# A change to a kernel

A Trainium2 kernel in Tile. Each change is traced through the code before it is run; then its result is given, and at the end why.

## The inputs

From the reference program:

~~~python
D_MODEL = 1024
BATCH = 1
SEQ = 256
DEPTH = 1
HEAD_DIM = 64
MIX_WIDTH = D_MODEL
WIDTH_A = MIX_WIDTH // 2
WIDTH_B = MIX_WIDTH - WIDTH_A
N_HEADS_A = WIDTH_A // HEAD_DIM
DIFF_V_DIM = 2 * HEAD_DIM
N_HEADS_B = WIDTH_B // DIFF_V_DIM
DILATED_PATTERNS = ((128, 1), (512, 4), (2048, 16))
D_FF = 2816
CONV_WIDTH = 3
NUM_BUCKETS = 32
MAX_DISTANCE = 2048
N_BIAS_HEADS = N_HEADS_A + N_HEADS_B
Q_BLOCK = 128
EPS = 1e-6
NEG = -1e30
PROJ_WIDTH = 3 * WIDTH_A + 2 * N_HEADS_B * 2 * HEAD_DIM + WIDTH_B
CTX_LEN = 256
GRID_W = 64
MIX_WIDTH_2 = D_MODEL
HY_WIDTH = MIX_WIDTH_2 // 2
HG_WIDTH = MIX_WIDTH_2 - HY_WIDTH
HG_HEADS = 4
HG_HEAD_DIM = HG_WIDTH // HG_HEADS
HY_ORDER = 2
HY_SHORT = 3
HY_BANDS = 16
HY_POS_DIM = 2 * HY_BANDS + 1
HY_FILTER_HIDDEN = 64
HY_DECAY_TARGET = 1e-2
HY_FAST_DECAY = 0.3
HY_SLOW_DECAY = 1.5
HY_WINDOW_SHIFT = 0.05
CHUNK = 64
N_EXPERTS = 16
CAPACITY_FACTOR = 2
EXPERT_FF = 2 * D_MODEL
IN_COLS = 3 * HY_WIDTH + 5 * HG_WIDTH
def setup_inputs(seed=0):
    out = dict(first_inputs(seed))
    for name, value in second_inputs(seed + 1).items():
        if name != "x":
            out[name + "_2"] = value
    return out
def setup_inputs(seed=0):
    import zlib
    import numpy as np
    out = dict(_drawn_inputs(seed))
    spreads = {}
    factors = {'norm1_g': 3.06,
     'q_norm_a': 7.298,
     'k_norm_a': 8.0,
     'q_norm_b': 6.647,
     'k_norm_b': 6.339,
     'lambda_k1': 7.873,
     'lambda_q2': 8.0,
     'lambda_k2': 8.0,
     'conv_b': 4.768,
     'ctx_2': 8.0,
     'c_ctx_2': 8.0,
     'ada_b_2': 3.243,
     'norm1_g_2': 3.586,
     'hy_conv_b_2': 8.0,
     'hy_freq1_2': 8.0,
     'hy_freq2_2': 8.0,
     'hy_norm_g_2': 6.25,
     'hg_lb_2': 8.0,
     'hg_norm_g_2': 8.0,
     'norm2_g_2': 6.467}
    for name, (base, spread) in spreads.items():
        noise = np.random.default_rng([zlib.crc32(name.encode()), seed]).standard_normal(out[name].shape)
        drawn = base * np.exp(spread * noise) if base else spread * noise
        out[name] = __import__('jax').numpy.asarray(drawn.astype(out[name].dtype))
    for name, factor in factors.items():
        out[name] = (out[name] * factor).astype(out[name].dtype)
    return out
~~~

## The kernel

This version passes the check below. Parts that the changes do not touch are left out, as marked.

~~~python
import math
from contextlib import ExitStack
import numpy as np
import concourse.bass as bass
import concourse.tile as tile
from concourse import mybir
F32 = mybir.dt.float32
F32R = mybir.dt.float32r
U8 = mybir.dt.uint8
I32 = mybir.dt.int32
AF = mybir.ActivationFunctionType
OP = mybir.AluOpType
PSUM = bass.MemoryType.PSUM
DRAM = bass.MemoryType.DRAM
D = 1024
S = 256
KT = D // 128
F1 = 2816
NE = 16
CAP = 32
FE = 2048
EPS = 1e-6
_VECS = [
# ... lines 24 to 28 left out
_HALF = ["q_norm_a", "k_norm_a", "q_norm_b", "k_norm_b"]
_PAD = ["lambda_q1", "lambda_k1", "lambda_q2", "lambda_k2",
        "hy_pos_b1_2", "hy_freq1_2", "hy_pos_b2_2", "hy_freq2_2"]
_VOFF = {}
# ... lines 33 to 36 left out
NV = _o
_BIG = ["x", "ctx_2", "w_ada", "w_in", "w_out", "w_up", "w_down", "ada_w_2", "w_in_2", "w_out_2",
        "router_w_2", "exp_w1_2", "exp_w3_2", "exp_w2_2", "rel_bias", "hy_pos_w1_2", "hy_pos_w2_2",
        "hy_pos_w3_2", "b_ada", "ada_b_2", "final_g_2"]
def _pack_vectors(inputs):
    cols = []
    for n, w in _VECS:
        cols.append(np.ascontiguousarray(inputs[n]).reshape(w, 128))
    for n in _HALF:
        v = np.ascontiguousarray(inputs[n]).reshape(64)
        cols.append(np.concatenate([v, v]).reshape(1, 128))
    for n in _PAD:
        v = np.ascontiguousarray(inputs[n]).reshape(64)
        cols.append(np.concatenate([v, np.zeros(64, np.float32)]).reshape(1, 128))
    return np.ascontiguousarray(np.concatenate(cols, axis=0).T)
def _constants():
    f32 = np.float32
# ... lines 54 to 66 left out
    iota = np.tile(np.arange(1, CAP + 1, dtype=f32)[None], (128, 1))
# ... lines 68 to 74 left out
    L = S
# ... lines 76 to 106 left out
def host_arrays(inputs):
    arrays = {"k_vecs": _pack_vectors(inputs)}
    for n in _BIG:
        a = np.ascontiguousarray(inputs[n])
        arrays[n] = a
    arrays.update(_constants())
    return {"in_" + k: v for k, v in arrays.items()}
def drive(main, *sides):
    done = [0] * len(sides)
    for i, f in enumerate(main):
        f()
        for j, (g, m) in enumerate(sides):
            while done[j] * len(main) < m * (i + 1):
                next(g, None)
                done[j] += 1
class Prog:
    NRAW, NW, NMB = 7, 14, 7
    def __init__(self, tc, A, out, es, dbg=None):
        self.tc, self.nc, self.A, self.out = tc, tc.nc, A, out
        self.dbg = dbg or (lambda name, ap: None)
        self.keep = es.enter_context(tc.tile_pool(name="keep", bufs=1))
        self.ring = es.enter_context(tc.tile_pool(name="ring", bufs=1))
        self.ps = es.enter_context(tc.tile_pool(name="ps", bufs=1, space=PSUM))
        self.dr = es.enter_context(tc.tile_pool(name="dr", bufs=1, space=DRAM))
        self.nl = 0
        self.sin = None
        self.pool_share = 3
    def raw(self, name="raw"):
        return self.ring.tile([128, 1024], F32, name=name, tag="raw", bufs=self.NRAW)
    def w(self, name):
        return self.cross.tile([128, 512], F32R, name=name, tag="w", bufs=self.NW)
    def hx(self, name, dt=F32):
        return self.cross.tile([128, 1024], dt, name=name, tag="hx", bufs=8)
    def cx(self, name, dt=F32):
        return self.cross.tile([128, 1024], dt, name=name, tag="cx", bufs=3)
    def s4(self, name, dt=F32):
        return self.sb.tile([128, 1024], dt, name=name, tag="s4", bufs=self.NS4)
    def s2(self, name, dt=F32, tag="s2"):
        return self.sb.tile([128, 512], dt, name=name, tag=tag, bufs=self.NS2[tag])
    def n2(self, name, dt=F32):
        return self.nb.tile([128, 512], dt, name=name, tag="n2", bufs=self.NN2)
    def s1(self, name, tag="s1"):
        return self.sb.tile([128, 256], F32, name=name, tag=tag, bufs=self.NS1[tag])
    def tiny(self, name, n):
        return self.nb.tile([128, n], F32, name=name, tag=name, bufs=2)
    def yx(self, name, dt=F32):
        return self.keep.tile([128, 1024], dt, name=name, tag="yx", bufs=4)
    def bank(self, tag, name, bufs=1):
        return self.ps.tile([128, 512], F32, name=name, tag=tag, bufs=bufs)
    def mm(self, name="mm"):
        return self.bank("mm", name, 2)
    def pj(self, name="pj"):
        return self.bank("pj", name, 2)
    def acc(self, name):
        return [self.bank(f"b{i}", name) for i in range(4)]
    def sub(self, l, x, r, eng=None):
        if eng is None:
            self.nl += 1
            eng = self.nc.gpsimd if self.nl % self.pool_share == 0 else self.nc.vector
        eng.tensor_tensor(out=l, in0=x, in1=r.bitcast(F32), op=OP.subtract)
    def split(self, x, r, l, eng=None):
        self.nc.scalar.activation(r, x, AF.Copy)
        self.sub(l, x, r, eng)
    def split_w(self, x):
        k = x.shape[1]
        r, l = (self.w(n).rearrange("p (k c) -> p k c", k=k) for n in ("wr", "wl"))
        self.split(x, r, l)
        return r, l
    def load_k8(self, w, c0):
        out = []
        for i in range(2):
            r3 = self.raw().rearrange("p (k c) -> p k c", k=4)
            self.nc.sync.dma_start(out=r3, in_=w.rearrange("(k p) c -> p k c", p=128)[:, 4 * i:4 * i + 4, c0:c0 + 256])
            out.append(r3)
        return out
    def proj_T(self, w, c0, hn, ps):
        mm = self.nc.tensor.matmul
        raws = self.load_k8(w, c0)
        for m in range(2):
            for i in range(2):
                wr, wl = self.split_w(raws[i][:, :, m * 128:m * 128 + 128])
                for j in range(4):
                    k = 4 * i + j
                    xr, xl = hn[k]
                    mm(ps[:, m, :], wr[:, j, :], xr, start=k == 0, stop=False)
                    mm(ps[:, m, :], wr[:, j, :], xl, start=False, stop=False)
                    mm(ps[:, m, :], wl[:, j, :], xr, start=False, stop=k == KT - 1)
    def proj_R(self, w, c0, hn, ps):
        mm = self.nc.tensor.matmul
        raws = self.load_k8(w, c0)
        ws = [self.split_w(raws[i // 2][:, 2 * (i % 2):2 * (i % 2) + 2, :]) for i in range(4)]
        for t in range(2):
            sl = slice(t * 128, t * 128 + 128)
            for k in range(KT):
                (wr, wl), j = ws[k // 2], k % 2
                xr, xl = hn[k]
                mm(ps[:, t, :], xr[:, sl], wr[:, j, :], start=k == 0, stop=False)
                mm(ps[:, t, :], xr[:, sl], wl[:, j, :], start=False, stop=False)
                mm(ps[:, t, :], xl[:, sl], wr[:, j, :], start=False, stop=k == KT - 1)
# ... lines 206 to 212 left out
        def mms(c, kk, part):
            wr, wl = part
            sl = slice(c % 4 * 128, c % 4 * 128 + 128)
            xr, xl = xs[kk]
            o = acc[c // 2][:, c % 2 * 256:c % 2 * 256 + 256]
            nc.tensor.matmul(o, wr[:, 0, sl], xr, start=first and kk == 0 and c % 2 == 0, stop=False)
            nc.tensor.matmul(o, wr[:, 0, sl], xl, start=False, stop=False)
            nc.tensor.matmul(o, wl[:, 0, sl], xr, start=False, stop=last and kk == 1 and c % 2 == 1)
# ... lines 221 to 232 left out
    def rsqrt_cols(self, x):
        v = self.nc.vector
        n = x.shape[1]
        y, a = self.tiny("ry", n), self.tiny("ra", n)
        v.tensor_scalar(y.bitcast(I32), x.bitcast(I32), 1, None, op0=OP.arith_shift_right)
        v.tensor_scalar(y.bitcast(I32), y.bitcast(I32), -1.0, float(0x5F3759DF), op0=OP.mult, op1=OP.add)
        for _ in range(3):
            v.scalar_tensor_tensor(a, y, -0.5, x, op0=OP.mult, op1=OP.mult)
            v.tensor_mul(a, a, y)
            v.scalar_tensor_tensor(y, a, 1.5, y, op0=OP.add, op1=OP.mult)
        return y
    def rsqrt(self, ms, y, a):
        nc = self.nc
        if self.sin is not None:
            with self.tc.issue_after(self.sin.ins):
                nc.scalar.preload_act_table_set("natural_log_exp_and_others")
                nc.scalar.activation(y, ms, AF.Ln, bias=self.eps)
            self.sin = None
        else:
            nc.scalar.activation(y, ms, AF.Ln, bias=self.eps)
        nc.scalar.activation(y, y, AF.Exp, scale=-0.5)
        nc.vector.scalar_tensor_tensor(a, ms, EPS, y, op0=OP.add, op1=OP.mult)
        nc.vector.scalar_tensor_tensor(a, a, -0.5, y, op0=OP.mult, op1=OP.mult)
        nc.vector.scalar_tensor_tensor(y, a, 1.5, y, op0=OP.add, op1=OP.mult)
        return y
    def squares(self, b, ms):
        nc = self.nc
        sq = self.n2("sq")
        nc.scalar.activation(sq, self.h[:, 2 * b:2 * b + 2, :].rearrange("p a b -> p (a b)"), AF.Square)
        if b < 3:
            nc.gpsimd.tensor_tensor(out=sq[:, :256], in0=sq[:, :256], in1=sq[:, 256:], op=OP.add)
        for j in range(1 if b < 3 else 2):
            nc.tensor.matmul(ms[:, :256], self.oD, sq[:, j * 256:j * 256 + 256], start=b == 0, stop=b == 3 and j == 1)
    def residual(self, acc, gate, logits=None):
        nc = self.nc
        ms = self.mm("ms")
        for b in range(4):
            for j in range(2):
                c = 2 * b + j
                nc.vector.scalar_tensor_tensor(self.h[:, c, :], acc[b][:, j * 256:j * 256 + 256], gate[:, c:c + 1],
                                               self.h[:, c, :], op0=OP.mult, op1=OP.add)
            self.squares(b, ms)
            if logits:
                for c in (2 * b, 2 * b + 1):
                    nc.tensor.matmul(logits[1][:NE, :S], logits[0][:, c, :], self.h[:, c, :], start=c == 0, stop=c == KT - 1)
        return ms
    def normed(self, ms, then=None):
        rs = self.n2("rs")
        self.rsqrt(ms[:, :256], rs[:, :256], rs[:, 256:])
        if then:
            then(rs[:, :256])
        for b in range(4):
            x = self.n2("xs").rearrange("p (a b) -> p a b", a=2)
            self.nc.vector.tensor_tensor(out=x, in0=self.h[:, 2 * b:2 * b + 2, :],
                                         in1=rs[:, None, :256].to_broadcast([128, 2, 256]), op=OP.mult)
            yield x
    def modulate(self, xs, a, b):
        nc = self.nc
        hn = []
        for p, x in enumerate(xs):
            if p % 2 == 0:
                r, l = self.hx("hr", F32R), self.hx("hl", F32R)
            o = p % 2 * 512
            for j in range(2):
                k = 2 * p + j
                sl = slice(o + j * 256, o + j * 256 + 256)
                nc.scalar.activation(r[:, sl], x[:, j, :], AF.Identity, bias=b[:, k:k + 1], scale=a[:, k:k + 1])
                nc.vector.tensor_scalar(x[:, j, :], x[:, j, :], a[:, k:k + 1], b[:, k:k + 1], op0=OP.mult, op1=OP.add)
                hn.append((r[:, sl], l[:, sl]))
            self.sub(l[:, o:o + 512], x.rearrange("p a b -> p (a b)"), r[:, o:o + 512],
                     nc.vector if p == 0 else nc.gpsimd)
        return hn
    def norm_part(self, of, gain, dst, i, extra=None, ps=None):
        nc = self.nc
        o, y, a = self.n2("no"), self.n2("rsy"), self.n2("rsa")
        nc.scalar.activation(o, of, AF.Square)
        ms = ps or self.bank("b2", "nms")
        nc.tensor.matmul(ms, self.o128, o, start=True, stop=True)
        y = self.rsqrt(ms, y, a)
        nc.vector.scalar_tensor_tensor(o, of, gain, y, op0=OP.mult, op1=OP.mult)
        if extra is not None:
            nc.vector.tensor_tensor(out=o, in0=o, in1=extra, op=OP.mult)
        r, l = (x[:, 512 * i:512 * i + 512] for x in dst)
        self.split(o, r, l, nc.vector)
        return [(r[:, j * 256:j * 256 + 256], l[:, j * 256:j * 256 + 256]) for j in range(2)]
    def ada(self, w, stat, bias, c0, n, cols):
        nc = self.nc
        ps = self.bank("b1", "ada")
        for k in range(KT):
            for i in range(n // 2):
                raw = self.raw()
                nc.sync.dma_start(out=raw, in_=w[k * 128:k * 128 + 128, c0 + i * 1024:c0 + i * 1024 + 1024])
                for g in range(2):
                    q = 32 * (2 * i + g)
                    nc.tensor.matmul(ps[q:q + 32, :], stat[:, k, :], raw[:, g * 512:g * 512 + 512],
                                     start=k == 0, stop=k == KT - 1)
            if k < KT - 1:
                yield
        self.ada_cols(ps, "b1", bias, c0, n, cols)
        yield
    def ada_cols(self, ps, tag, bias, c0, n, cols):
        nc = self.nc
        rows = self.n2("arow")[:32 * n]
        nc.vector.tensor_copy(rows, ps[:32 * n])
        tp = self.bank(tag, "adat", 2 if tag == "mm" else 1).rearrange("p (j r) -> p j r", j=4)
        for j in range(4):
            nc.tensor.transpose(tp[:, j, :32 * n], rows[:, j * 128:j * 128 + 128], self.ident[:32 * n, :32 * n])
        o = c0 // 128
        v4 = lambda x: x.rearrange("p (g j) -> p g j", g=n)
        for i, c in enumerate(cols):
            src = tp[:, :, :32 * n].rearrange("p j (g r) -> p g j r", g=n)[:, :, :, 16 * i]
            nc.vector.tensor_tensor(out=v4(c[:, o:o + 4 * n]), in0=src, in1=v4(self.v(bias, o, 4 * n)), op=OP.add)
    def ada_v(self, w, act, bias, c0, cols):
        nc = self.nc
        a = self.sb.tile([128, 1024], F32, name="adav", tag="adav", bufs=2)
        for k in range(KT):
            raw = self.raw()
            nc.sync.dma_start(out=raw, in_=w[k * 128:k * 128 + 128, c0:c0 + 1024])
            if k:
                nc.vector.scalar_tensor_tensor(a, raw, act[:, k:k + 1], a, op0=OP.mult, op1=OP.add)
            else:
                nc.vector.tensor_scalar(a, raw, act[:, 0:1], None, op0=OP.mult)
            if k < KT - 1:
                yield
        ps = self.mm("ada")
        for g in range(2):
            nc.tensor.matmul(ps[32 * g:32 * g + 32, :], self.one[:, :32], a[:, g * 512:g * 512 + 512],
                             start=True, stop=True)
        yield
        self.ada_cols(ps, "mm", bias, c0, 2, [cols])
        yield
    def silu_rep(self, cols, name):
        nc = self.nc
        n = len(cols)
        st = self.mid.tile([128, KT, 32], F32, name=name)
        acts = []
        for i, c in enumerate(cols):
            a = self.mid.tile([128, KT], F32, name=f"{name}c{i}")
            acts.append(a)
            nc.scalar.activation(a, c, AF.Silu)
            w = 32 // n
            nc.vector.tensor_copy(st[:, :, i * w:(i + 1) * w], a[:, :, None].to_broadcast([128, KT, w]))
        return st, acts[0]
    def scale_cols(self, g, sc, name):
        o = self.keep.tile([128, 8], F32, name=name)
        self.nc.vector.scalar_tensor_tensor(o, sc, 1.0, g, op0=OP.add, op1=OP.mult)
        return o
    def adas(self):
        A = self.A
        w1, w2 = A["in_w_ada"][0], A["in_ada_w_2"][0]
        yield from self.ada(w2, self.st2, "ada_b_2", 0, 4, [self.mod2, self.mod2c])
        yield from self.ada(w1, self.st1, "b_ada", 2048, 4, [self.mod1])
        yield from self.ada(w1, self.st1, "b_ada", 4096, 2, [self.mod1])
        yield from self.ada_v(w1, self.act1, "b_ada", 5120, self.mod1)
        for i in range(2, 6):
            yield from self.ada_v(w2, self.act2, "ada_b_2", i * 1024, self.mod2)
    def v(self, name, i=0, n=None):
        o = _VOFF[name] + i
        return self.vec[:, o:o + (n or 1)]
    def consts(self):
        nc, A, keep, cross = self.nc, self.A, self.keep, self.cross
        self.vec = keep.tile([128, NV], F32, name="vec")
        nc.sync.dma_start(out=self.vec, in_=A["in_k_vecs"])
        self.h = keep.tile([128, KT, S], F32, name="h")
        self.ident = keep.tile([128, 128], F32, name="ident")
        self.eps = keep.tile([128, 1], F32, name="eps")
        nc.vector.memset(self.eps, EPS)
        self.oD = keep.tile([128, 128], F32, name="oD")
        nc.vector.memset(self.oD, 1.0 / D)
        self.o128 = self.mid.tile([128, 128], F32, name="o128")
        nc.vector.memset(self.o128, 1.0 / 128)
        self.one = self.mid.tile([128, 128], F32, name="one")
        nc.vector.memset(self.one, 1.0)
        self.st1, self.act1 = self.silu_rep([self.v("c", 0, 8)], "st1")
        self.st2, self.act2 = self.silu_rep([self.v("c_2", 0, 8), self.v("c_ctx_2", 0, 8)], "st2")
        self.mod1 = keep.tile([128, 48], F32, name="mod1")
        self.mod2 = keep.tile([128, 48], F32, name="mod2")
        self.mod2c = keep.tile([128, 16], F32, name="mod2c")
        self.zT = self.s1("zT")
        nc.sync.dma_start(out=self.zT, in_=A["in_k_c2"][:, :256])
        self.w12 = self.s1("w12")
        nc.gpsimd.memset(self.w12, 0.0)
        nc.sync.dma_start(out=self.w12[0:33, 0:64], in_=A["in_hy_pos_w1_2"][0])
        nc.sync.dma_start(out=self.w12[0:64, 128:192], in_=A["in_hy_pos_w2_2"][0])
        self.w3 = [self.s4("w3") for _ in range(2)]
        for i in range(2):
            nc.gpsimd.memset(self.w3[i][64:128], 0.0)
        nc.sync.dma_start(out=self.ident, in_=A["in_k_c1"][:, :128])
        self.xrow = [self.hx("xrow") for _ in range(2)]
        for t in range(2):
            nc.sync.dma_start(out=self.xrow[t], in_=A["in_x"][0, t * 128:t * 128 + 128, :])
        for i in range(2):
            nc.sync.dma_start(out=self.w3[i][0:64], in_=A["in_hy_pos_w3_2"][0, :, i * 1024:i * 1024 + 1024])
        self.bd = self.sb.tile([128, 128], F32, name="bd")
        nc.sync.dma_start(out=self.bd, in_=A["in_k_c1"][:, 128:256])
    def consts_2(self):
        nc, A = self.nc, self.A
        self.win = self.s4("win")
        nc.sync.dma_start(out=self.win, in_=A["in_k_c2"][:, 256:1280])
    def consts_3(self):
        nc, A, cross = self.nc, self.A, self.cross
        self.lnc = self.sb.tile([128, 512], F32, name="lnc")
        nc.sync.dma_start(out=self.lnc, in_=A["in_k_c1"][:, 256:768])
    def dft(self):
        c2 = self.s4("c2")
        self.nc.sync.dma_start(out=c2, in_=self.A["in_k_c2"][:, 1280:])
        self.fc = c2[:, :512].rearrange("p (t c) -> p t c", t=2)
        self.fs = c2[:, 512:].rearrange("p (t c) -> p t c", t=2)
    def late_consts(self):
        nc, A, cross = self.nc, self.A, self.cross
        self.masks = self.mid.tile([128, 7, 128], U8, name="masks")
        mf = self.s4("mf")[:, :896]
        nc.sync.dma_start(out=mf, in_=A["in_k_masks"])
        nc.vector.tensor_copy(self.masks.rearrange("p a b -> p (a b)"), mf)
        self.zero = self.mid.tile([128, 256], F32, name="zero")
        nc.vector.memset(self.zero, 0.0)
        a0, a1 = self.v("hg_lb_2", 0, 8), self.v("hg_lb_2", 8, 8)
# ... lines 450 to 459 left out
        self.lb = self.mid.tile([128, 8], F32, name="lb")
        nc.vector.tensor_mul(self.lb, e0, e1)
        self.olb = self.mid.tile([128, 8], F32, name="olb")
        nc.vector.tensor_scalar(self.olb, self.lb, -1.0, 1.0, op0=OP.mult, op1=OP.add)
    def rel_bias_rows(self):
        nc, A = self.nc, self.A
        oh = self.s2("oh", tag="bias")[:32]
        nc.sync.dma_start(out=oh, in_=A["in_k_bucket"])
        rb = self.mid.tile([32, 12], F32, name="rb")
        nc.sync.dma_start(out=rb, in_=A["in_rel_bias"])
        ps = self.mm("rbps")
        nc.tensor.matmul(ps[:12, :], rb, oh, start=True, stop=True)
        sbt = self.s2("rbs", tag="bias")
        nc.vector.tensor_copy(sbt[:12], ps[:12])
        self.bias_d = self.dr.tile([12, 512], F32, name="bias_d")
        nc.sync.dma_start(out=self.bias_d, in_=sbt[:12])
    def x_in(self):
        nc = self.nc
        ms = self.bank("b0", "ms0")
        for b in range(4):
# ... lines 480 to 484 left out
            if b % 2:
                nc.scalar.activation(self.h[:, 2 * b:2 * b + 2, :], ps, AF.Copy)
            else:
                nc.vector.tensor_copy(self.h[:, 2 * b:2 * b + 2, :], ps)
# ... lines 489 to 493 left out
        nc.vector.tensor_scalar(a, ps, b, fr, op0=OP.add, op1=OP.mult)
# ... lines 495 to 506 left out
    def filters(self):
# ... lines 508 to 545 left out
        self.finv = self.mid.tile([128, 2, 4], F32, name="finv")
# ... lines 547 to 554 left out
        for o in range(2):
# ... lines 556 to 559 left out
            for f in range(2):
                fsl = slice(f * 128, f * 128 + 128)
                for m, src, dst in ((self.fc, sm, self.fA), (self.fs, df, self.fB)):
                    ps = self.bank("b0" if src is sm else "b3", "fsp")
                    for t in range(2):
                        nc.tensor.matmul(ps, m[:, t, fsl], src[:, t, :], start=t == 0, stop=t == 1)
                    nc.scalar.activation(dst[f][:, o, :], ps, AF.Copy)
            ps = self.bank("b0", "fny")
            for t in range(2):
# ... lines 569 to 571 left out
    def bias_tile(self, h):
        d = self.bias_d
        t = self.s2("bias", tag="bias")
        self.nc.sync.dma_start(out=t.rearrange("p (a b) -> p a b", a=2),
                               in_=bass.AP(tensor=d.tensor, offset=d.offset + 512 * h + 128,
                                           ap=[[1, 128], [-128, 2], [1, 256]]))
        return t
    def qk_norm(self, ps, gain, out, is_q):
        nc = self.nc
        pf = ps.rearrange("p a b -> p (a b)")
        x, y, a = (self.n2(n) for n in ("sq", "rsy", "rsa"))
        nc.scalar.activation(x, pf, AF.Square)
        ms = self.bank("b2", "qms")
        nc.tensor.matmul(ms, self.bd, x, start=True, stop=True)
        y = self.rsqrt(ms, y, a)
        if is_q:
            nc.vector.tensor_mul(x, pf, y)
            for e in range(2):
                pp = slice(64 * e, 64 * e + 64)
                o = out[pp, e::2, :].rearrange("p h (t q) -> p h t q", t=2)[:, :, :, ::-1]
                nc.scalar.activation(o, x[pp].rearrange("p (h t q) -> p h t q", h=2, t=2), AF.Copy)
        else:
            nc.vector.scalar_tensor_tensor(out.rearrange("p a b -> p (a b)"), pf, gain, y, op0=OP.mult, op1=OP.mult)
    def softmax_unit(self, qz, kT, bias, gain=None, prev=None):
        nc = self.nc
        ps = self.mm("sc")
# ... lines 598 to 601 left out
        for t in range(2):
            sl = slice(t * 256, t * 256 + 256)
            nc.vector.tensor_tensor_reduce(s[:, sl], ps[:, sl], bias[:, sl], -0.125, 3e38, OP.add, OP.min,
                                           mn[:, t:t + 1])
        for t in range(2):
            sl = slice(t * 256, t * 256 + 256)
            nc.scalar.activation(s[:, sl], s[:, sl], AF.Exp, bias=mn[:, t:t + 1], scale=-1.0,
                                 accum_out=sm[:, t:t + 1])
        nc.vector.reciprocal(ri, sm)
# ... lines 611 to 619 left out
    def probs_T(self, p):
        nc = self.nc
        pT = self.mm("pT").rearrange("p (a b) -> p a b", a=2)
        for t in range(2):
            for kt in range(2):
                cs = t * 256 + kt * 128
                nc.tensor.transpose(pT[:, kt, t * 128:t * 128 + 128], p[:, cs:cs + 128], self.ident)
        o = self.s2("pTs", tag="pT").rearrange("p (a b) -> p a b", a=2)
        v4 = lambda x: x.rearrange("p a (t q) -> p a t q", t=2)
        nc.scalar.activation(v4(o)[:, :, :, ::-1], v4(pT), AF.Copy)
        return o
    def attn_start(self):
        nc = self.nc
        self.qz, self.kT, self.V = {}, {}, {}
        self.gq = self.mid.tile([128, 2], F32, name="gq")
        for i, x in enumerate("ab"):
            nc.vector.tensor_mul(self.gq[:, i:i + 1], self.v("q_norm_" + x), self.v("k_norm_" + x))
        self.oT = []
    def attn_proj(self, s):
# ... lines 639 to 653 left out
        def vv(i):
            if i == 0:
                self.V[s] = self.s4("va").rearrange("p (t c) -> p t c", t=2)
            ps = self.pj("v").rearrange("p (t c) -> p t c", t=2)
            self.proj_R(w, base + 1024 + i * 256, self.hn, ps)
            self.late = nc.scalar.activation(self.V[s][:, :, i * 256:i * 256 + 256], ps, AF.Copy)
        return [lambda: qk(0, 1), lambda: qk(0, 0), lambda: vv(0),
                lambda: qk(1, 1), lambda: qk(1, 0), lambda: vv(1)]
    def attn_A(self):
# ... lines 663 to 665 left out
        for h in range(9):
            nxt = None
            if h < 8:
                bias = self.bias_tile(h)
                nc.gpsimd.tensor_tensor(out=bias, in0=bias, in1=self.lnc, op=OP.add)
                nxt = self.softmax_unit(self.qz[0, h // 4][:, h % 4, :], self.kT[0][:, h // 2, :], bias)
            if prev is not None:
                g = h - 1
# ... lines 674 to 687 left out
    def attn_B(self):
# ... lines 689 to 697 left out
        nlam = self.mid.tile([128, 1], F32, name="nlam")
# ... lines 699 to 701 left out
        sg = self.mid.tile([128, 1], F32, name="sg")
# ... lines 703 to 705 left out
        for u in range(9):
            nxt = None
            if u < 8:
                h, e = divmod(u, 2)
                if e == 0:
                    bias = self.bias_tile(8 + h)
                nxt = self.softmax_unit(self.qz[1, h // 2][:, 2 * (h % 2) + e, :], self.kT[1][:, h, :], bias,
                                        nlam if e else None, prev if e else None)
            if u and u % 2 == 0:
# ... lines 715 to 725 left out
    def out_proj(self, w, xs, gate, order=(0, 1, 2, 3), logits=None):
        acc = self.acc("wo")
        for n, i in enumerate(order):
            self.down(w, 2 * i, xs[2 * i:2 * i + 2], acc, n == 0, n == 3)
        return self.residual(acc, gate, logits)
    def ffn(self):
        nc = self.nc
        wu, wd = self.A["in_w_up"][0], self.A["in_w_down"][0]
        acc = self.acc("dn")
        us, xs = {}, {}
        def up(i, half):
            ps = self.pj("up").rearrange("p (a b) -> p a b", a=2)
            self.proj_T(wu, half * F1 + i * 256, self.hn, ps)
            u = self.s2("u").rearrange("p (a b) -> p a b", a=2)
            for m in range(2):
                ch = half * 22 + 2 * i + m
                nc.scalar.activation(u[:, m, :], ps[:, m, :], AF.Identity, bias=self.v("conv_b", ch),
                                     scale=self.v("conv_w", 44 + ch))
                nc.vector.scalar_tensor_tensor(u[:, m, 1:], ps[:, m, :S - 1], self.v("conv_w", ch), u[:, m, 1:],
                                               op0=OP.mult, op1=OP.add)
                nc.vector.scalar_tensor_tensor(u[:, m, :S - 1], ps[:, m, 1:], self.v("conv_w", 88 + ch),
                                               u[:, m, :S - 1], op0=OP.mult, op1=OP.add)
            us[half] = u.rearrange("p a b -> p (a b)")
            if half:
                self.last_silu = nc.scalar.activation(us[1], us[1], AF.Silu)
                nc.gpsimd.tensor_tensor(out=us[0], in0=us[0], in1=us[1], op=OP.mult)
                r, l = self.s2("ar", F32R), self.s2("al", F32R)
                self.split(us[0], r, l, nc.vector)
                xs[i] = [(r[:, j * 256:j * 256 + 256], l[:, j * 256:j * 256 + 256]) for j in range(2)]
        def dn(i):
            self.down(wd, 2 * i, xs.pop(i), acc, i == 0, i == 10)
        steps = []
        for i in range(12):
            if i < 11:
                steps += [lambda i=i: up(i, 0), lambda i=i: up(i, 1)]
            if i:
                steps.append(lambda i=i: dn(i - 1))
        return steps, acc
    def gates_from(self, ps, d, i, f, k):
        nc = self.nc
        sg = self.n2("sgm").rearrange("p (a b) -> p a b", a=2)
        nc.scalar.activation(sg, ps, AF.Sigmoid)
        for j in range(2):
            h = 4 * d + 2 * i + j
            nc.vector.tensor_scalar(f[:, 2 * i + j, :], sg[:, j, :], self.olb[:, h:h + 1], self.lb[:, h:h + 1],
                                    op0=OP.mult, op1=OP.add)
        nc.vector.tensor_scalar(k[:, 2 * i:2 * i + 2, :], f[:, 2 * i:2 * i + 2, :], -1.0, 1.0,
                                op0=OP.mult, op1=OP.add)
    v4 = staticmethod(lambda x: x.rearrange("p (h t) -> p h t", h=4))
    def hg_z(self, x, d, i, f, k):
        ps = self.pj("z").rearrange("p (a b) -> p a b", a=2)
        self.proj_T(self.A["in_w_in_2"][0], 2560 + 512 * d + 256 * i, x, ps)
        self.gates_from(ps, d, i, f, k)
    def hg_v(self, x, i, v):
        ps = self.pj("i").rearrange("p (t c) -> p t c", t=2)
        self.proj_R(self.A["in_w_in_2"][0], 2048 + 256 * i, x, ps)
        self.nc.scalar.activation(v[:, :, i * 256:i * 256 + 256], ps, AF.Copy, scale=128.0 ** -0.5)
    def context(self):
        nc, A, v4 = self.nc, self.A, self.v4
# ... lines 785 to 789 left out
        for t in range(2):
            ss = self.tiny("ss", 2)
            for h in range(2):
                junk = self.n2("nj")
                nc.scalar.activation(junk, cx[t][:, h * 512:h * 512 + 512], AF.Square, accum_out=ss[:, h:h + 1])
            m = self.tiny("ms1", 1)
# ... lines 796 to 800 left out
        for p in range(4):
# ... lines 802 to 804 left out
            o = p % 2 * 512
            x = self.n2("xs").rearrange("p (a b) -> p a b", a=2)
            for j in range(2):
                k = 2 * p + j
                sl = slice(o + j * 256, o + j * 256 + 256)
                for t in range(2):
                    nc.tensor.transpose(ps[:, j, t * 128:t * 128 + 128], cx[t][:, k * 128:k * 128 + 128], self.ident)
                nc.scalar.activation(r[:, sl], ps[:, j, :], AF.Identity, bias=b1x[:, k:k + 1], scale=g1x[:, k:k + 1])
                nc.vector.tensor_scalar(x[:, j, :], ps[:, j, :], g1x[:, k:k + 1], b1x[:, k:k + 1],
                                        op0=OP.mult, op1=OP.add)
# ... lines 815 to 817 left out
        V = self.cx("vc").rearrange("p (t c) -> p t c", t=2)
# ... lines 819 to 822 left out
        for d in range(2):
# ... lines 824 to 836 left out
            for t in range(2):
                ps = self.mm("kr")
                for h in range(4):
                    nc.tensor.transpose(ps[:, h * 128:h * 128 + 128], kc[:, h, t * 128:t * 128 + 128], self.ident)
                o = self.n2("krs")
                nc.scalar.activation(o, ps, AF.Copy)
                kr.append(o)
            st = self.mm("st")
# ... lines 845 to 848 left out
            so = self.mid.tile([128, 512], F32, name=f"S{d}")
# ... lines 850 to 852 left out
    def mix_proj(self):
# ... lines 854 to 856 left out
        def hyena_in(j, i):
# ... lines 858 to 862 left out
            for m in range(2):
# ... lines 864 to 866 left out
                p4 = ps[:, m, :].rearrange("p (r c) -> p r c", r=4)
                nc.scalar.activation(o, ps[:, m, :], AF.Identity, bias=self.v("hy_conv_b_2", ch),
                                     scale=self.v("hy_conv_w_2", 12 + ch))
                nc.vector.scalar_tensor_tensor(o4[:, :, 1:], p4[:, :, :63], self.v("hy_conv_w_2", ch),
# ... lines 871 to 873 left out
        def z(d, i):
            if i == 0:
                self.F[d], self.K[d] = v4(self.s4("fl")), v4(self.s4("kl"))
            self.hg_z(self.hn, d, i, self.F[d], self.K[d])
        def silu_T(c0, i, o):
            ps = self.pj("q").rearrange("p (a b) -> p a b", a=2)
            self.proj_T(w, c0 + 256 * i, self.hn, ps)
            s = self.n2("qs").rearrange("p (a b) -> p a b", a=2)
            self.last_sigmoid = nc.scalar.activation(s, ps, AF.Sigmoid)
            nc.vector.tensor_mul(o[:, 2 * i:2 * i + 2, :], ps, s)
        def q(i):
            if i == 0:
                self.q = v4(self.s4("q"))
            silu_T(1536, i, self.q)
        def vv(i):
            if i == 0:
                self.vl = self.s4("vl").rearrange("p (t c) -> p t c", t=2)
            self.hg_v(self.hn, i, self.vl)
        def g(i):
            if i == 0:
                self.sg = v4(self.s4("sg"))
            silu_T(3584, i, self.sg)
# ... lines 896 to 898 left out
    def long_conv(self, vT, order, x, eng):
        nc = self.nc
        vR = []
        for t in range(2):
            ps = self.bank(f"b{t}", "vR")
            for ct in range(4):
                nc.tensor.transpose(ps[:, ct * 128:ct * 128 + 128], vT[:, ct, t * 128:t * 128 + 128], self.ident)
            o = self.n2("vRs")
            nc.scalar.activation(o, ps, AF.Copy)
            vR.append(o)
        yield
        Y = []
        for f in range(2):
            fsl = slice(f * 128, f * 128 + 128)
            U = []
# ... lines 914 to 923 left out
            if f == 0:
                ny = self.n2("ny")[0:1, :]
                nc.vector.tensor_copy(ny, m2[0:1, :])
                nc.vector.memset(m2[0:1, :], 0.0)
# ... lines 928 to 934 left out
        for ct in range(4):
# ... lines 936 to 942 left out
            t1 = self.s1("lc")
            nc.scalar.activation(t1, ps[:, :256], AF.Copy, scale=self.finv[:, order, ct:ct + 1])
            nc.vector.scalar_tensor_tensor(t1, vT[:, ct, :], self.v("hy_bias_2", 4 * order + ct), t1,
                                           op0=OP.mult, op1=OP.add)
# ... lines 947 to 971 left out
    def scan(self):
# ... lines 973 to 975 left out
        AT = self.AT = [v4(self.s4("AT")) for _ in range(2)]
# ... lines 977 to 980 left out
        def scores(xk, xq):
            for t in range(2):
                ps = self.mm("A")
                for h in range(4):
                    sl = slice(t * 128, t * 128 + 128)
                    nc.tensor.matmul(ps[:, h * 128:h * 128 + 128], xk[:, h, sl], xq[:, h, sl], start=True, stop=True)
                yield t, ps.rearrange("p (h c) -> p h c", h=4)
        for t, ps in scores(ks, q):
            nc.scalar.activation(AT[t][:, :, t * 128:t * 128 + 128], ps, AF.Copy)
        yield
        blk = lambda x, b: x.rearrange("p h (n b) -> p (h n) b", b=2 * b)
        tf, tb = ff.rearrange("p h t -> p (h t)"), fb.rearrange("p h t -> p (h t)")
        for lev in range(8):
# ... lines 994 to 997 left out
            for dst, src, sl in ((xq, qf, hi), (xq, qb, lo), (xk, kf, lo), (xk, kb, hi)):
                nc.scalar.activation(blk(dst, b)[:, :, sl], blk(src, b)[:, :, sl], AF.Copy)
            if lev < 7:
                for t, ps in scores(xk, xq):
                    nc.vector.copy_predicated(AT[t][:, :, t * 128:t * 128 + 128],
                                              self.masks[:, lev, None, :].to_broadcast([128, 4, 128]), ps)
            else:
                for t in range(2):
# ... lines 1006 to 1009 left out
                    nc.scalar.activation(AT[t][:, :, (1 - t) * 128:(1 - t) * 128 + 128],
                                         ps.rearrange("p (h c) -> p h c", h=4), AF.Copy)
            tf2, tb2 = (x.rearrange("p (n c) -> p n c", c=2) for x in (tf, tb))
            bc = lambda x, i: x[:, :, i:i + 1].to_broadcast([128, n, b])
# ... lines 1014 to 1045 left out
    def router(self):
# ... lines 1047 to 1050 left out
        self.b2 = self.mod2[:, 24:32]
        rwb = self.n2("rwb")[:, :KT * NE]
        nc.vector.tensor_tensor(out=rwb.rearrange("p (k e) -> p k e", k=KT), in0=self.rw,
                                in1=self.b2[:, :, None].to_broadcast([128, KT, NE]), op=OP.mult)
        sm = self.tiny("rwbs", NE)
        nc.vector.tensor_reduce(sm, rwb.rearrange("p (k e) -> p e k", k=KT), mybir.AxisListType.X, OP.add)
        ps = self.pj("lb")
        nc.tensor.matmul(ps[:NE, :1], sm, self.one[:, :1], start=True, stop=True)
        self.lgb = self.keep.tile([NE, 1], F32, name="lgb")
# ... lines 1060 to 1062 left out
    def route(self, ms, lg):
        nc, A, mo = self.nc, self.A, self.mo
        a2, b2 = self.a2, self.b2
        zero = mo.tile([NE, S], F32, name="zero16")
        nc.vector.memset(zero, 0.0)
        lgs = self.s1("lgs")
        def logits(rs):
            nc.vector.tensor_tensor(out=lgs[:NE], in0=lg[:NE, :S], in1=rs[:NE], op=OP.mult)
            nc.vector.tensor_scalar(lgs[:NE], lgs[:NE], self.lgb, None, op0=OP.add)
# ... lines 1072 to 1092 left out
        m8 = mo.tile([NE, 8], F32, name="m8")
# ... lines 1094 to 1106 left out
        for p, x in enumerate(hm):
            for j in range(2):
                k = 2 * p + j
                nc.scalar.activation(x[:, j, :], x[:, j, :], AF.Identity, bias=b2[:, k:k + 1], scale=a2[:, k:k + 1])
        xr, xl = [], []
        for t in range(2):
            for hf in range(2):
                r, l = self.w("xsr"), self.w("xsl")
                ps = self.mm("rps")
                for j in range(4):
                    k = 4 * hf + j
                    nc.tensor.transpose(ps[:, j * 128:j * 128 + 128], hm[k // 2][:, k % 2, t * 128:t * 128 + 128],
                                        self.ident)
                nc.scalar.activation(r, ps, AF.Copy)
                nc.vector.tensor_tensor(out=l, in0=ps, in1=r.bitcast(F32), op=OP.subtract)
                xr.append(r)
# ... lines 1123 to 1125 left out
        self.gt = mo.tile([128, 2, NE, CAP], F32, name="gt")
# ... lines 1127 to 1133 left out
        def gather(k):
# ... lines 1135 to 1142 left out
            if k % 2:
                nc.scalar.activation(self.xg[k], ps, AF.Copy)
            else:
                nc.vector.tensor_copy(self.xg[k], ps)
        return gather
    def stream(self):
        while True:
            for f, n, m in ((self.raw, 2, self.NRAW // 2), (self.hx, 2, 4), (self.cx, 2, 1), (self.mwb, 1, self.NMB),
                            (self.wq, 4, 3)):
                for _ in range(m):
                    yield [f("mw") for _ in range(n)]
    def mwb(self, name):
        return self.mo.tile([128, 2048], F32, name=name, tag="mwb", bufs=self.NMB)
    def wq(self, name):
        return self.cross.tile([128, 512], F32, name=name, tag="w", bufs=self.NW)
    def load(self, src):
        out = []
        for x in next(self.tiles):
            n = x.shape[1] // 512
            a = src(len(out), n)
            o = x.rearrange("p (k d) -> p k d", k=a.shape[1]) if len(a.shape) == 3 else x
            self.nc.sync.dma_start(out=o, in_=a)
            out += [x[:, i * 512:i * 512 + 512] for i in range(n)]
        return out
    def moe(self, gather):
        nc, A = self.nc, self.A
        self.tiles = self.stream()
        mm = nc.tensor.matmul
        def combine(st, ysb, h, e):
            for t in range(2):
                mm(out[t][h], st[:, t * 128:t * 128 + 128], ysb, start=e == 0, stop=e == NE - 1)
        for e in range(NE):
# ... lines 1175 to 1184 left out
            if e == 0:
                out = [[self.bank(f"b{2 * h + t}", "mo") for h in range(2)] for t in range(2)]
            sa, ac = self.n2("msa"), self.n2("mac")
            nc.scalar.activation(sa, ps[0], AF.Silu)
            nc.vector.tensor_mul(ac, sa, ps[1])
            tp = self.mm("mt")
            for j in range(4):
                nc.tensor.transpose(tp[:, j * 128:j * 128 + 128], ac[:, j * 128:j * 128 + 128], self.ident)
            at = self.n2("mat")
            nc.vector.tensor_copy(at, tp)
            sp = self.mm("msp")
# ... lines 1196 to 1200 left out
            st = self.s1("mst")
            nc.scalar.activation(st, sp[:, :S], AF.Copy)
            w2 = A["in_exp_w2_2"][0, e].rearrange("(k p) d -> p k d", p=128)
            def fc2(yp, kt, rhs):
                g, j = divmod(kt, 4)
                mm(yp[32 * j:32 * j + 32, :], at[:, j * 128 + g * 32:j * 128 + g * 32 + 32], rhs,
                   start=kt < 4, stop=kt >= 12)
            if e < NE - 1:
                yp = [self.mm("my0"), self.mm("my1")]
                for c in range(8):
                    def src(q, n):
                        k = 2 * c + q // 2
                        if n == 1:
                            return w2[:, k, q % 2 * 512:q % 2 * 512 + 512]
                        return w2[:, k] if n == 2 else w2[:, k:k + 2]
                    w = self.load(src)
                    for q in range(4):
                        fc2(yp[q % 2], 2 * c + q // 2, w[q])
                ysb = [self.n2("mys0"), self.n2("mys1")]
                nc.scalar.activation(ysb[0], yp[0], AF.Copy)
                nc.vector.tensor_copy(ysb[1], yp[1])
                for h in range(2):
                    combine(st, ysb[h], h, e)
            else:
                for h in range(2):
                    yp = self.mm(f"my{h}")
                    for c in range(4):
                        w = self.load(lambda q, n: w2[:, 4 * c + q:4 * c + q + n, h * 512:h * 512 + 512])
                        for q in range(4):
                            fc2(yp, 4 * c + q, w[q])
                    ysb = self.n2(f"mys{h}")
                    nc.scalar.activation(ysb[:, :256], yp[:, :256], AF.Copy)
                    nc.vector.tensor_copy(ysb[:, 256:], yp[:, 256:])
                    combine(st, ysb, h, e)
# ... lines 1235 to 1237 left out
    def rows_back(self):
# ... lines 1239 to 1247 left out
        fgd = A["in_final_g_2"]
        self.fg = self.hx("fg")
        nc.sync.dma_start(out=self.fg, in_=bass.AP(tensor=fgd.tensor, offset=fgd.offset, ap=[[0, 128], [1, D]]))
        tp = self.mm("g4t")
        nc.tensor.transpose(tp[:8, :128], self.mod2[:, 40:48], self.ident)
        g8 = mo.tile([8, 128], F32, name="g8")
        nc.vector.tensor_copy(g8, tp[:8, :128])
        d = self.dr.tile([8, 128], F32, name="gated")
        nc.sync.dma_start(out=d, in_=g8)
        self.g4 = self.hx("g4")
        nc.sync.dma_start(out=self.g4, in_=bass.AP(tensor=d.tensor, offset=d.offset, ap=[[0, 128], [1, D]]))
        self.fss = mo.tile([128, 4], F32, name="fss")
    def finish(self, h, out):
        nc = self.nc
        hs = slice(h * 512, h * 512 + 512)
        for t in range(2):
            x = self.hrow[t][:, hs]
            tmp = self.n2("res")
            nc.vector.tensor_mul(tmp, out[t][h], self.g4[:, hs])
            (nc.vector if h else nc.gpsimd).tensor_tensor(out=x, in0=x, in1=tmp, op=OP.add)
            nc.scalar.activation(tmp, x, AF.Square, accum_out=self.fss[:, 2 * t + h:2 * t + h + 1])
            if h == 0:
                nc.gpsimd.tensor_tensor(out=x, in0=x, in1=self.fg[:, hs], op=OP.mult)
        if h == 0:
            return
        for t in range(2):
            m = self.tiny("fm", 1)
            nc.vector.tensor_add(m, self.fss[:, 2 * t:2 * t + 1], self.fss[:, 2 * t + 1:2 * t + 2])
            nc.vector.tensor_scalar(m, m, 1.0 / D, EPS, op0=OP.mult, op1=OP.add)
            rs = self.rsqrt_cols(m)
            nc.scalar.activation(self.hrow[t][:, :512], self.hrow[t][:, :512], AF.Copy, scale=rs)
            nc.vector.scalar_tensor_tensor(self.hrow[t][:, hs], self.hrow[t][:, hs], rs, self.fg[:, hs],
                                           op0=OP.mult, op1=OP.mult)
            nc.sync.dma_start(out=self.out[0, t * 128:t * 128 + 128, :], in_=self.hrow[t])
    def build(self):
        A, tc, nc = self.A, self.tc, self.nc
        pool = lambda n: tc.tile_pool(name=n, bufs=1, reuse_waits="tile")
        self.rw = self.keep.tile([128, KT, NE], F32, name="rw")
        self.iota = self.keep.tile([128, CAP], F32, name="iota")
        self.NN2, self.NS1 = 6, {"s1": 5}
        with pool("cross") as self.cross:
            self.nb = self.cross
            with pool("mid") as self.mid:
                with pool("attn") as self.sb:
                    self.NS4, self.NS2 = 8, {"bias": 2, "sp": 4, "pT": 2}
                    self.consts()
                    flt = self.filters()
                    next(flt)
                    next(flt)
                    ada0 = self.ada(A["in_w_ada"][0], self.st1, "b_ada", 0, 4, [self.mod1])
                    next(ada0)
                    next(ada0)
                    ms = self.x_in()
                    xs = list(self.normed(ms))
                    self.consts_2()
                    for i in range(6):
                        next(ada0)
                        if i in (1, 3):
                            next(flt)
                        if i == 3:
                            self.dft()
                    g1 = self.scale_cols(self.v("norm1_g", 0, 8), self.mod1[:, 8:16], "g1c")
                    self.hn = self.modulate(xs, g1, self.mod1[:, 0:8])
                    self.attn_start()
                    adas = self.adas()
                    pa = self.attn_proj(0)
                    drive(pa[:1], (flt, 1))
                    self.rel_bias_rows()
                    self.consts_3()
                    drive(pa[1:], (flt, 3), (adas, 6))
                    drive(self.attn_proj(1), (self.attn_A(), 9), (adas, 9))
                    self.late_consts()
                    ctx = self.context()
                    next(ctx)
                    drive([lambda: next(ctx)] * 3, (self.attn_B(), 9), (adas, 9))
                    ms = self.out_proj(A["in_w_out"][0], self.oT, self.mod1[:, 16:24])
                    self.dbg("h1", self.h)
                with pool("ffn") as self.sb:
                    self.NS2 = {"s2": 8}
                    g2 = self.scale_cols(self.v("norm2_g", 0, 8), self.mod1[:, 32:40], "g2c")
                    self.hn = self.modulate(self.normed(ms), g2, self.mod1[:, 24:32])
                    next(ctx)
                    next(ctx)
                    steps, acc = self.ffn()
                    drive(steps[:2], (ctx, 1))
                    drive(steps[2:], (adas, 45))
                    ms = self.residual(acc, self.mod1[:, 40:48])
                    with tc.issue_after(self.last_silu.ins):
                        nc.scalar.preload_act_table_set("natural_log_exp_and_others")
                    self.dbg("hb1", self.h)
                with pool("mix") as self.sb:
                    self.NS4, self.NS2, self.NS1 = 11, {"m": 5}, {"s1": 3}
                    self.dft()
                    c3 = self.s4("c3")
                    nc.sync.dma_start(out=c3, in_=A["in_k_c3"])
                    self.ic = c3[:, :512].rearrange("p (t c) -> p t c", t=2)
                    self.isn = c3[:, 512:].rearrange("p (t c) -> p t c", t=2)
                    g3 = self.scale_cols(self.v("norm1_g_2", 0, 8), self.mod2[:, 8:16], "g1d")
                    self.hn = self.modulate(self.normed(ms), g3, self.mod2[:, 0:8])
                    next(ctx)
                    next(ctx)
                    P = self.mix_proj()
                    self.yh, self.yg = [], []
                    hy = self.hyena()
                    drive(P["z"], (ctx, 1))
                    drive(P["zb"] + P["v"])
                    drive(P["q"] + P["x1"], (hy, 3))
                    scan = self.scan()
                    self.router()
                    drive(P["g"] + P["i"], (hy, 5), (scan, 5))
                    with tc.issue_after(self.last_sigmoid.ins):
                        nc.scalar.preload_act_table_set("natural_log_exp_and_others")
                    drive(P["x2"], (scan, 4))
                    so = self.scan_out()
                    next(so)
                    next(hy)
                    next(so)
                    for _ in hy:
                        pass
                    lg = self.pj("lg")
                    ms = self.out_proj(A["in_w_out_2"][0], self.yh + self.yg, self.mod2[:, 16:24],
                                       (2, 3, 0, 1), (self.rw, lg))
                    self.dbg("x2", self.h)
            with pool("moe") as self.mo:
                self.sb = self.mo
                self.NS1 = {"s1": 4}
                self.moe(self.route(ms, lg))
def program(tc, A, out, dbg=None):
    with ExitStack() as es:
        Prog(tc, A, out, es, dbg).build()
def kernel(**inputs):
    import concourse.bacc as bacc
    from concourse.bass_utils import run_bass_kernel_spmd
    nc = bacc.Bacc("TRN2", target_bir_lowering=False, num_devices=1)
    arrays = host_arrays(inputs)
    A = {n: nc.dram_tensor(n, a.shape, mybir.dt.from_np(a.dtype), kind="ExternalInput").ap()
         for n, a in arrays.items()}
    out = nc.dram_tensor("out_0_dram", (1, S, D), F32, kind="ExternalOutput").ap()
    with tile.TileContext(nc) as tc:
        program(tc, A, out)
    r = run_bass_kernel_spmd(nc, [arrays], core_ids=[0])
    return r.results[0]["out_0_dram"]
~~~

## The check

Each version is built for the chip and then run in the instruction-level simulator with its race detector on. The run must end, and the outputs must be finite and agree with the reference within bounds. A version can fail by a data race, a semaphore race, a deadlock, NaN or inf, wrong values, a read of memory that it has not written, or a refusal by the build. The simulator fills memory that was never written with NaN and refuses most reads of bytes that still belong to an earlier tile. Tile gives a tile its slot at its first write; tiles of one tag take their slots in the order in which the code first writes them, while other ready work may be reordered; a deadlock over slots is found when the kernel is built.

## Change 1, to the kernel above

~~~diff
--- before.py
+++ after.py
@@ -328,12 +328,14 @@
                                      start=k == 0, stop=k == KT - 1)
             if k < KT - 1:
                 yield
-        self.ada_cols(ps, "b1", bias, c0, n, cols)
+        self.ada_cols(self.ada_rows(ps, n), "b1", bias, c0, n, cols)
         yield
-    def ada_cols(self, ps, tag, bias, c0, n, cols):
-        nc = self.nc
+    def ada_rows(self, ps, n):
         rows = self.n2("arow")[:32 * n]
-        nc.vector.tensor_copy(rows, ps[:32 * n])
+        self.nc.scalar.activation(rows, ps[:32 * n], AF.Copy)
+        return rows
+    def ada_cols(self, rows, tag, bias, c0, n, cols):
+        nc = self.nc
         tp = self.bank(tag, "adat", 2 if tag == "mm" else 1).rearrange("p (j r) -> p j r", j=4)
         for j in range(4):
             nc.tensor.transpose(tp[:, j, :32 * n], rows[:, j * 128:j * 128 + 128], self.ident[:32 * n, :32 * n])
@@ -359,8 +361,9 @@
             nc.tensor.matmul(ps[32 * g:32 * g + 32, :], self.one[:, :32], a[:, g * 512:g * 512 + 512],
                              start=True, stop=True)
         yield
-        self.ada_cols(ps, "mm", bias, c0, 2, [cols])
+        rows = self.ada_rows(ps, 2)
         yield
+        self.ada_cols(rows, "mm", bias, c0, 2, [cols])
     def silu_rep(self, cols, name):
         nc = self.nc
         n = len(cols)
~~~

### Trace

1. The diff, hunk by hunk.
   - In `ada`, the last call becomes `self.ada_cols(self.ada_rows(ps, n), "b1", ...)`. It touches PSUM tag `b1` and SBUF tag `n2`.
   - The new `ada_rows` allocates the `arow` tile (tag `n2`, `[128, 512]`, sliced to 32n rows) and evacuates `ps` with a ScalarE Copy where VectorE `tensor_copy` did it before. `ada_cols` now takes `rows`.
   - In `ada_v`, `rows = self.ada_rows(ps, 2)` comes before the last `yield`, and `self.ada_cols(rows, "mm", ...)` moves after it. It touches tag `mm` (2 banks) and `mod1`/`mod2` columns.

2. Operands of the new evacuation. `self.nc.scalar.activation(rows, ps[:32 * n], AF.Copy)` reads fp32 PSUM and writes fp32 SBUF, 128 or 64 partitions starting at 0. The Trainium skill page "PSUM — Partial Sum Buffer" lets ScalarE read PSUM at any dtype. All rows of `ps[:32*n]` are written: in `ada`, q = 0, 32, 64, 96 for n=4, and 0, 32 for n=2; in `ada_v`, g = 0, 1 gives rows 0 to 63. Legal and fully written.

3. Does tag `b1` with one buffer still turn over in `ada`? The order is matmuls to `ps`, Copy to `rows`, then transposes into `tp` on `b1`. The Copy is the last reader of `ps` and is emitted before the first write of `tp`, so `tp` waits only on earlier work. Closed by `self.ada_cols(self.ada_rows(ps, n), "b1", ...)`, whose argument is evaluated first.

4. Does `arow`, held over a yield in `ada_v`, block the six `n2` slots? All `ada_v` work happens in the ffn drive (counted below). The main steps there use `s2`, `raw`, `w`, `pj` and the accumulators, with no `n2` between the two halves. The next resume emits the transposes that read `arow`. Tag `mm` has no tile from these main steps either. No slot cycle appears.

5. Yields per generator. `ada` yields for k = 0..6, then once after the columns: 8. `ada_v` yields for k = 0..6 (7), after the ones-matmuls (8), and after `ada_rows` (9). The count is still 9, but `ada_cols` now runs on the tenth resume, which for all but the last call is also the first resume of the next `ada_v`.

6. `ada0` gets `next(ada0)` twice, then six times in `for i in range(6)`: 8. Its columns are emitted before the eighth yield, so `self.mod1[:, 8:16]` is written before `scale_cols`. Closed.

7. Resumes given to `adas`. The drives with `(adas, 6)`, `(adas, 9)`, `(adas, 9)` give 24, which is exactly the three `ada` calls (3 × 8). The ffn drive gives `(adas, 45)`. In `drive`, `while done[j] * len(main) < m * (i + 1)` at the last i, with i + 1 = len(main), stops at done = 45. `steps` has 22 + 11 = 33 entries, so main length is 31: trip i=0 gives 2 resumes (2·31 ≥ 45), i=15 reaches 24, i=30 reaches 45.

8. `ada_v` calls within the 45. Call 1 (`mod1`, c0 5120) evacuates rows at resume 9 and emits columns at 10. Calls i = 2, 3, 4 for `mod2` emit columns at 19, 28 and 37 becoming the resumes after their ends; spelled out per call: call 1 at 10, i=2 at 19, i=3 at 28, i=4 at 37, i=5 at 46. Resume 45 runs `rows = self.ada_rows(ps, 2)` of i=5 and stops at the yield. Is there a 46th? `build` shows every use of `adas`, and after `drive(steps[2:], (adas, 45))` there is none. Dropping a suspended generator does not run its tail.

9. What stays unwritten? For i=5, c0 = 5120, o = 40, n = 2, so `c[:, o:o + 4 * n]` is `mod2[:, 40:48]`. The first `ada` for `w2` covers 0:16, and i = 2, 3, 4 cover 16:40. No other printed line writes 40:48. Earlier readers are served: `mod1[:, 40:48]` is emitted at resume 10, before `residual(acc, self.mod1[:, 40:48])`; `mod2[:, 16:24]` and `mod2[:, 24:32]` also precede their readers.

10. Who reads 40:48? `nc.tensor.transpose(tp[:8, :128], self.mod2[:, 40:48], self.ident)` in `rows_back`. It feeds `g8`, `gated`, `self.g4`, and then `nc.vector.tensor_mul(tmp, out[t][h], self.g4[:, hs])` in `finish`. The caller of `rows_back` is in left-out lines, but `finish` needs `g4`. `mod2` lives in `keep`, allocated for the whole program, and its columns 40:48 were never written, so the transpose reads NaN fill. The orphan `arow` has a writer and no reader, which is harmless.

11. Weighing. The evacuation on ScalarE, bank turnover and slots close. The missing 46th resume is certain on every schedule: the last gate columns are never produced, and the first thing to meet it is the TensorE read of never-written `mod2[:, 40:48]`. NaN in the output would be its consequence, so it ranks second. The forecast is a read of unwritten memory.

Verdict before the run: it reads memory that it has not written, or goes out of bounds (chance of passing: 2 in 100).

### Result

The version produced NaN or inf.

~~~text
NonfiniteError: g4t_10737 has 1024 nan elements, 100%
~~~

## Trying a fix

Steps 8 to 10 found this fault. The 1024 NaN elements are all 8 × 128 of `tp[:8, :128]`, the tile `g4t`, transposed from unwritten `mod2[:, 40:48]`. The drive must supply the 46th resume, which keeps `ada_cols` after the yield.

~~~diff
--- before.py
+++ after.py
@@ -1334,5 +1334,5 @@
                     steps, acc = self.ffn()
                     drive(steps[:2], (ctx, 1))
-                    drive(steps[2:], (adas, 45))
+                    drive(steps[2:], (adas, 46))
                     ms = self.residual(acc, self.mod1[:, 40:48])
                     with tc.issue_after(self.last_silu.ins):
~~~

At the last of the 31 main steps `drive` now reaches 46 resumes, so the last `ada_v` runs its `ada_cols` and writes `mod2[:, 40:48]`; the generator then ends, which `next(g, None)` accepts. The changed pacing moves some resumes by one main step, but those steps use neither `n2` nor `mm`. The earlier columns still precede their readers. A second fault hidden by the NaN remains a small risk. Chance of passing: 95 in 100.

The patched version passed the check.

The run confirms the missing resume; the patched version was not run on a chip. The patch cures the fault: the tail now runs, the evacuation stays on ScalarE and the columns stay after the yield, so nothing of the change is given up. That the main steps use neither `n2` nor `mm` rests partly on left-out lines of `down`, a guess there. Neither hunk of change 1 was tested alone.

## Why change 1 failed

The rule comes from the code: a generator runs only as far as it is resumed, so work behind its last `yield` costs one resume more. Before the change `ada_cols` stood before that yield, and 45 sufficed. The NaN is the simulator's fill. A chip would be harmed too (not run): without the write, leftover SBUF bytes would become the gate multiplied in by `finish`.

The trace in hindsight. The trace found the cause; the reported kind was not the one it put first. Steps 7 to 9 decided it, and their counts hold. Step 11 is false in its ranking of NaN, "so it ranks second": the message reports NaN already at the transpose result, before any output, and no refused read. Step 4 rested partly on left-out lines of `down` when it listed what the ffn steps use, and step 10 on the unseen caller of `rows_back`; the message settles that the transpose ran. The pass of the patched version settles, for the simulator, that the ScalarE evacuation and the `arow` held over a yield cause no failure.

To carry over. When a change moves work past the last `yield` of a generator driven by fixed counts, recount the resumes every caller gives, through to the tail of the last call, and find who reads what that tail writes.
